# A change to a kernel

A Trainium2 kernel in Tile for eight cores. Each change is traced through the code before it is run; then its result is given, and at the end why.

## The reference

~~~python
import math
import jax, jax.numpy as jnp
from jax import lax
import numpy as np
D_MODEL = 1024
BATCH = 1
SEQ = 512
DEPTH = 2
N_META = 16
EXPAND = 2
D_INNER = EXPAND * D_MODEL
GLA_HEADS = 4
GLA_DK = D_INNER // 2
GLA_DV = D_INNER
GLA_HK = GLA_DK // GLA_HEADS
GLA_HV = GLA_DV // GLA_HEADS
GLA_RANK = 16
GLA_TAU = 16.0
GLA_CHUNK = 64
GLA_PROJ = 2 * GLA_DK + GLA_DV + D_INNER + GLA_RANK
DIFF_HEAD_DIM = 128
DIFF_HEADS = D_INNER // (2 * DIFF_HEAD_DIM)
DIFF_PROJ = 4 * D_INNER
DIFF_QBLOCK = 128
REL_BUCKETS = 32
REL_MAX_EXACT = 16
REL_MAX_DIST = 128
EPS = 1e-6
N_GLA = (DEPTH + 1) // 2
N_DIFF = DEPTH // 2
kernel_name = "hybrid_gla_diffattn_meta_trunk"
def rmsnorm(x, g):
    xf = x.astype(jnp.float32)
    y = xf * lax.rsqrt(jnp.mean(xf * xf, axis=-1, keepdims=True) + EPS)
    return (y * g.astype(jnp.float32)).astype(x.dtype)
def head_rms(o):
    return o * lax.rsqrt(jnp.mean(o * o, axis=-1, keepdims=True) + EPS)
def gla_chunk(S, inp):
    q, k, v, lg = inp
    c = q.shape[2]
    b = jnp.cumsum(lg, axis=2)
    causal = jnp.tril(jnp.ones((c, c), dtype=bool))
    rel = b[:, :, :, None, :] - b[:, :, None, :, :]
    decay = jnp.exp(jnp.where(causal[:, :, None], rel, -jnp.inf))
    attn = jnp.einsum('bhid,bhjd,bhijd->bhij', q, k, decay)
    o = (jnp.einsum('bhij,bhjv->bhiv', attn, v)
         + jnp.einsum('bhid,bhdv->bhiv', q * jnp.exp(b), S))
    b_last = b[:, :, -1:, :]
    S_new = (jnp.exp(b_last[:, :, 0, :])[..., None] * S
             + jnp.einsum('bhjd,bhjv->bhdv', k * jnp.exp(b_last - b), v))
    return S_new, o
def gla_branch(xn, w_in, w_gate_up, b_gate, gnorm, w_out):
    B, L, _ = xn.shape
    f32 = jnp.float32
    proj = xn @ w_in
    q, k, v, z, g_lr = jnp.split(
        proj, [GLA_DK, 2 * GLA_DK, 2 * GLA_DK + GLA_DV, 2 * GLA_DK + GLA_DV + D_INNER], axis=-1)
    lg = jax.nn.log_sigmoid((g_lr @ w_gate_up + b_gate).astype(f32)) / GLA_TAU
    def heads(t, hd):
        return t.astype(f32).reshape(B, L, GLA_HEADS, hd).transpose(0, 2, 1, 3)
    q = heads(q, GLA_HK) * (GLA_HK ** -0.5)
    k, lg, v = heads(k, GLA_HK), heads(lg, GLA_HK), heads(v, GLA_HV)
    S0 = jnp.zeros((B, GLA_HEADS, GLA_HK, GLA_HV), f32)
    S1, o_meta = gla_chunk(S0, (q[:, :, :N_META], k[:, :, :N_META],
                                v[:, :, :N_META], lg[:, :, :N_META]))
    n_chunks = (L - N_META) // GLA_CHUNK
    def chunks(t):
        t = t[:, :, N_META:]
        return jnp.moveaxis(t.reshape(B, GLA_HEADS, n_chunks, GLA_CHUNK, t.shape[-1]), 2, 0)
    _, o_real = lax.scan(gla_chunk, S1, (chunks(q), chunks(k), chunks(v), chunks(lg)))
    o_real = jnp.moveaxis(o_real, 0, 2).reshape(B, GLA_HEADS, L - N_META, GLA_HV)
    o = jnp.concatenate([o_meta, o_real], axis=2)
    o = head_rms(o.transpose(0, 2, 1, 3)).reshape(B, L, D_INNER) * gnorm.astype(f32)
    y = jax.nn.silu(z.astype(f32)) * o
    return (y.astype(xn.dtype) @ w_out)
def t5_bucket(n):
    nf = jnp.maximum(n, 1).astype(jnp.float32)
    large = REL_MAX_EXACT + (jnp.log(nf / REL_MAX_EXACT)
                             / math.log(REL_MAX_DIST / REL_MAX_EXACT)
                             * (REL_BUCKETS - REL_MAX_EXACT)).astype(jnp.int32)
    large = jnp.minimum(large, REL_BUCKETS - 1)
    return jnp.where(n < REL_MAX_EXACT, n, large)
def diff_branch(xn, w_in, lam_vecs, gnorm, w_out, rel_table, lambda_init):
    B, L, _ = xn.shape
    H, d = DIFF_HEADS, DIFF_HEAD_DIM
    f32 = jnp.float32
    proj = xn @ w_in
    q, k, v, z = jnp.split(proj, 4, axis=-1)
    lv = lam_vecs.astype(f32)
    lam = jnp.exp(jnp.sum(lv[0] * lv[1])) - jnp.exp(jnp.sum(lv[2] * lv[3])) + lambda_init
    n_blocks = -(-L // DIFF_QBLOCK)
    Lp = n_blocks * DIFF_QBLOCK
    pad = ((0, 0), (0, Lp - L), (0, 0))
    q = jnp.pad(q.astype(f32), pad).reshape(B, n_blocks, DIFF_QBLOCK, H, 2, d)
    q_blocks = q.transpose(1, 0, 3, 4, 2, 5)
    kh = jnp.pad(k.astype(f32), pad).reshape(B, Lp, H, 2, d).transpose(0, 2, 3, 1, 4)
    vh = jnp.pad(v.astype(f32), pad).reshape(B, Lp, H, 2 * d).transpose(0, 2, 1, 3)
    table = rel_table.astype(f32)
    kpos = jnp.arange(Lp, dtype=jnp.int32)
    scale = d ** -0.5
    def block(args):
        qb, start = args
        qpos = start + jnp.arange(DIFF_QBLOCK, dtype=jnp.int32)
        dist = qpos[:, None] - kpos[None, :]
        bias = jnp.moveaxis(table[t5_bucket(jnp.maximum(dist, 0))], -1, 0)
        s = jnp.einsum('bhpqd,bhpkd->bhpqk', qb, kh) * scale + bias[None, :, None]
        s = jnp.where(dist >= 0, s, -jnp.inf)
        p = jax.nn.softmax(s, axis=-1)
        a = p[:, :, 0] - lam * p[:, :, 1]
        return jnp.einsum('bhqk,bhkv->bhqv', a, vh)
    starts = jnp.arange(n_blocks, dtype=jnp.int32) * DIFF_QBLOCK
    o = lax.map(block, (q_blocks, starts))
    o = o.transpose(1, 0, 3, 2, 4).reshape(B, Lp, H, 2 * d)[:, :L]
    o = head_rms(o) * gnorm.astype(f32) * (1.0 - lambda_init)
    y = jax.nn.silu(z.astype(f32)) * o.reshape(B, L, D_INNER)
    return (y.astype(xn.dtype) @ w_out)
def setup_float32(seed: int = 0) -> dict:
    key = jax.random.key(0)
    ks = jax.random.split(key, 16)
    nrm = jax.random.normal
    f32 = jnp.float32
    return {
        "x": nrm(ks[0], (BATCH, SEQ, D_MODEL), f32),
        "meta": nrm(ks[1], (N_META, D_MODEL), f32),
        "g_norm": 1.0 + 0.02 * nrm(ks[2], (DEPTH, D_MODEL), f32),
        "gla_w_in": nrm(ks[3], (N_GLA, D_MODEL, GLA_PROJ), f32) * D_MODEL ** -0.5,
        "gla_w_gate_up": nrm(ks[4], (N_GLA, GLA_RANK, GLA_DK), f32) * GLA_RANK ** -0.5,
        "gla_b_gate": 0.1 * nrm(ks[5], (N_GLA, GLA_DK), f32),
        "gla_gnorm": 1.0 + 0.02 * nrm(ks[6], (N_GLA, D_INNER), f32),
        "gla_w_out": nrm(ks[7], (N_GLA, D_INNER, D_MODEL), f32) * D_INNER ** -0.5,
        "diff_w_in": nrm(ks[8], (N_DIFF, D_MODEL, DIFF_PROJ), f32) * D_MODEL ** -0.5,
        "diff_lam": 0.1 * nrm(ks[9], (N_DIFF, 4, DIFF_HEAD_DIM), f32),
        "diff_gnorm": 1.0 + 0.02 * nrm(ks[10], (N_DIFF, 2 * DIFF_HEAD_DIM), f32),
        "diff_w_out": nrm(ks[11], (N_DIFF, D_INNER, D_MODEL), f32) * D_INNER ** -0.5,
        "rel_bias": 0.5 * nrm(ks[12], (REL_BUCKETS, DIFF_HEADS), f32),
        "g_final": 1.0 + 0.02 * nrm(ks[13], (D_MODEL,), f32),
    }
def reference_float32(x, meta, g_norm, gla_w_in, gla_w_gate_up, gla_b_gate, gla_gnorm, gla_w_out,
              diff_w_in, diff_lam, diff_gnorm, diff_w_out, rel_bias, g_final):
    B = x.shape[0]
    h = jnp.concatenate([jnp.broadcast_to(meta.astype(x.dtype)[None], (B, N_META, D_MODEL)), x], axis=1)
    gi = 0
    di = 0
    for i in range(DEPTH):
        hn = rmsnorm(h, g_norm[i])
        if i % 2 == 0:
            y = gla_branch(hn, gla_w_in[gi], gla_w_gate_up[gi], gla_b_gate[gi],
                           gla_gnorm[gi], gla_w_out[gi])
            gi += 1
        else:
            lambda_init = 0.8 - 0.6 * math.exp(-0.3 * i)
            y = diff_branch(hn, diff_w_in[di], diff_lam[di], diff_gnorm[di], diff_w_out[di],
                            rel_bias, lambda_init)
            di += 1
        h = h + y.astype(h.dtype)
    return rmsnorm(h[:, N_META:], g_final)
_drawn_inputs = setup_float32
def setup_float32(seed=0):
    import zlib
    import numpy as np
    out = dict(_drawn_inputs(seed))
    spreads = {}
    factors = {'gla_gnorm': 4.768, 'diff_gnorm': 8.0, 'g_final': 2.746}
    for name, (base, spread) in spreads.items():
        noise = np.random.default_rng([zlib.crc32(name.encode()), seed]).standard_normal(out[name].shape)
        drawn = base * np.exp(spread * noise) if base else spread * noise
        out[name] = __import__('jax').numpy.asarray(drawn.astype(out[name].dtype))
    for name, factor in factors.items():
        out[name] = (out[name] * factor).astype(out[name].dtype)
    return out
def setup_inputs():
    return {k: jnp.asarray(v).astype(jnp.bfloat16) for k, v in setup_float32(0).items()}
def reference(**inputs):
    out = reference_float32(**{k: v.astype(jnp.float32) for k, v in inputs.items()})
    return jax.tree.map(lambda v: v.astype(jnp.bfloat16), out)
~~~

## The kernel

This version passes the check below. Parts that the changes do not touch are left out, as marked.

~~~python
import math
import numpy as np
import ml_dtypes
from concourse import mybir
import concourse.bass as bass
from concourse.replica_groups import get_cc_xor_peer_info
AF = mybir.ActivationFunctionType
OP = mybir.AluOpType
AX = mybir.AxisListType
BF = mybir.dt.bfloat16
F32 = mybir.dt.float32
U16 = mybir.dt.uint16
L = 528
TN = [16, 128, 128, 128, 128]
# ... lines 15 to 21 left out
ARRIVE = dict(xr1=3.1, xr0=3.1, small=3.9, xr2=5.2, vecs=3.1, vecb=5.3, wv=7.2, xr3=8.0, wq=9.4, xr4=10.2, wz=11.8,
              wk=13.3, wup=13.4, big=14.5, wo=16.1, f32c=16.3, eme=16.3, wk1=17.9, wv1=19.5, relb=19.5, oh=19.6, wq1=21.2,
# ... lines 24 to 58 left out
def _consts():
    p = np.arange(128)[:, None]
    c = np.arange(128)[None, :]
    ident = (p == c).astype(np.float32)
# ... lines 63 to 66 left out
    small = np.concatenate([ident, ones, sel, sel4], axis=1)
# ... lines 68 to 91 left out
class Graph:
    HOP = {"P": 0.17, "A": 0.19, "V": 0.17, "D": 0.0}
    def __init__(self):
        self.nodes, self.writers, self.cls, self.caps, self.ext = [], {}, {}, {}, {}
        self.order = {}
        self.bias = 0.0
    def pool(self, cls, tiles):
        self.caps[cls] = [(0.0, t) for t in tiles]
    ORDERED = ("E", "uq", "uk", "ps", "ms", "p", "dd", "aT")
    def buf(self, key, cls):
        if key not in self.cls:
# ... lines 103 to 117 left out
    def wants(self, n):
        ks = [k for k in n["w"] if k in self.cls]
        if n["eng"] == "P":
            for s in n["succ"]:
                ks += [k for k in self.nodes[s]["w"] if k in self.cls and k not in ks and self.cls[k] != "bank"]
        return ks
    def run(self, B):
        N = self.nodes
# ... lines 126 to 132 left out
        free_t = {"P": 0.0, "A": 0.0, "V": 0.0, "D": 0.0}
        done, left, plan, seen = {}, set(range(len(N))), [], {}
        while left:
            cand = []
            for i in left:
# ... lines 138 to 141 left out
                for d in n["deps"]:
                    same = N[d]["eng"] == n["eng"]
                    t = max(t, done[d] + (0.06 if same and n["eng"] != "P" else 0.0 if same else self.HOP[N[d]["eng"]]))
                for k in n["r"]:
                    t = max(t, self.ext.get(k, 0.0))
                    if self.cls.get(k) == "bank" and k in seen and seen[k][0] != n["eng"]:
# ... lines 148 to 151 left out
                for k in self.wants(n):
                    if k not in B:
                        c = self.cls[k]
                        j = need.get(c, 0)
                        fl = self.caps[c]
# ... lines 157 to 163 left out
            assert cand, "no buffer left: " + str({c: len(v) for c, v in self.caps.items() if not v}) + str([k for k in B if k in self.cls and self.cls[k] == "bank" and uses[k]])
            t0 = min(c[0] for c in cand)
            e = N[min(cand)[2]]["eng"]
            t, _, i = min((c for c in cand if N[c[2]]["eng"] == e and c[0] <= t0 + 0.05), key=lambda c: c[1])
            n = N[i]
            for k in self.wants(n):
                if k not in B:
                    fl = self.caps[self.cls[k]]
# ... lines 172 to 174 left out
            end = t + n["cost"] * (1.5 if n["eng"] == "P" and t < 11.0 else 1.0)
# ... lines 176 to 179 left out
            for k in n["r"]:
                if self.cls.get(k) == "bank":
# ... lines 182 to 185 left out
            for k in set(n["r"]) | set(n["w"]):
                if k in uses:
                    uses[k].discard(i)
                    if not uses[k]:
                        self.caps[self.cls[k]].append((max(done[j] for j in done if k in N[j]["r"] or k in N[j]["w"]) + 0.17, B[k]))
# ... lines 191 to 193 left out
def _act(n):
    return 0.06 + n / 1200.0
def _dve(n, rate=1):
    return 0.07 + n / (960.0 * rate)
def kernel(tc, ins, outs):
    nc = tc.nc
    V, S, P, T, SY = nc.vector, nc.scalar, nc.gpsimd, nc.tensor, nc.sync
# ... lines 201 to 205 left out
    d_eme = nc.inline_tensor(c_eme, name="cs_eme")
    d_oh = nc.inline_tensor(c_oh, name="cs_oh")
    d_toep = nc.dram_tensor("toep", [128 * 383], BF)
    G8 = [list(range(8))]
    g = Graph()
    B = {}
    ALL = list(range(NT))
    REAL = [1, 2, 3, 4]
    pool_cm = tc.sbuf_pool(name="sb", bufs=1)
    ps_cm = tc.psum_pool(name="ps", bufs=1)
    with pool_cm as sb, ps_cm as psp:
        def pool(cls, n, shape, dt):
            g.pool(cls, [sb.tile(shape, dt, name=f"{cls}_{i}") for i in range(n)])
        g.pool("bank", [psp.tile([128, 512], F32, name=f"bank{i}") for i in range(8)])
        pool("xn", 2, [128, 1024], BF)
        pool("junk", 2, [128, 1024], BF)
        pool("sg", 3, [128, 288], F32)
        pool("ab", 3, [128, 128], F32)
        pool("E", 2, [128, 9 * 128], BF)
        pool("uq", 3, [128, 8 * 128], BF)
# ... lines 226 to 232 stand in the diff
        pool("sr", 2, [128, 16], BF)
        pool("hs", 2, [128, 8, 32], BF)
        pool("hg", 2, [128, 8, 32], F32)
        pool("hn", 4, [128, 256], BF)
        pool("p", 4, [128, L], BF)
        pool("dd", 2, [128, 256], BF)
        pool("aT", 2, [128, 640], BF)
        pool("ob", 2, [32, 1024], BF)
        pool("st", 48, [128, 8], F32)
        small = sb.tile([128, 274], BF, name="small")
        ident = small[:, 0:128]
        ones = small[:, 128:256]
        sel = small[:, 256:272]
        sel4 = small[:, 272:274]
        big = sb.tile([128, 9 * 128 + 7 * 64], BF, name="big")
        Wd = big[:, 0:1152].rearrange("p (l t) -> p l t", l=9)
        mmask = big[:, 1152:1600]
        f32c = sb.tile([128, 144], BF, name="f32c")
        eme = sb.tile([128, 18], BF, name="eme")
        vecs = sb.tile([16, 128], BF, name="vecs")
        vecb = sb.tile([12, 128], BF, name="vecb")
        vT = sb.tile([128, 28], F32, name="vT")
        g0T, g1T, gfT = vT[:, 0:8], vT[:, 8:16], vT[:, 20:28]
        gg = sb.tile([128, 2], F32, name="gg")
        xr = [sb.tile([n, 1024], BF, name=f"xr{i}") for i, n in enumerate(TN)]
        xT = sb.tile([128, 8, L], BF, name="xT")
        wvg = sb.tile([128, 8, 272], BF, name="wvg")
# ... lines 260 to 266 stand in the diff
        relb = sb.tile([33, 1], BF, name="relb")
# ... lines 268 to 274 stand in the diff
        PR = [sb.tile([n, 48 if n == 16 else 576 + i * 128], BF, name=f"PR{i}") for i, n in enumerate(TN)]
        sT = sb.tile([128, 2, L], BF, name="sT")
        vt = [sb.tile([128, 256], BF, name=f"vt{i}") for i in ALL]
        lg = [sb.tile([128, 128], BF, name=f"lg{i}") for i in ALL]
        tot = [sb.tile([128, 1], F32, name=f"tot{i}") for i in ALL]
        kc = {i: sb.tile([128, TO[i - 1]], BF, name=f"kc{i}") for i in (2, 3, 4)}
        h1T = sb.tile([128, 8, 64], F32, name="h1T")
        k1T = sb.tile([128, 2, L], BF, name="k1T")
        v1 = [sb.tile([128, 256], BF, name=f"v1{i}") for i in ALL]
        s1T = sT
        lam = sb.tile([128, 1], F32, name="lam")
        bhi = sb.tile([128, 383], BF, name="bhi")
        bm = sb.tile([128, 256], BF, name="bm")
        R = [sb.tile([n, 1026], BF, name=f"R{i}") for i, n in enumerate(TN)]
        x1T = [sb.tile([128, 8 * n], BF, name=f"x1T{i}") for i, n in enumerate(TN)]
        R2 = {i: sb.tile([128, 1024], BF, name=f"RR{i}") for i in REAL}
        og = {i: sb.tile([128, 1024], BF, name=f"og{i}") for i in REAL}
        clock, issue = [0.0], [0.6]
        def load(key, dst, src_, nbytes):
            SY.dma_start(out=dst, in_=src_)
            issue[0] += 0.38
            clock[0] = max(clock[0], issue[0] + 0.2) + max(nbytes / 332e3, 0.02)
            g.ext[key] = max(g.ext.get(key, 0.0), clock[0] + 0.95)
        S.dma_start(out=vecs[0:16, :], in_=ins["g_norm"][:, :].rearrange("l (k p) -> (l k) p", p=128))
        pid_t = P.partition_id()
        P.dma_start(out=wvg[:, :, 0:256], in_=ins["gla_w_in"][0, :, bass.ds(pid_t * 256 + 2048, 256)].rearrange(
            "(k p) c -> p k c", p=128))
        S.preload_act_table_set("natural_log_exp_and_others")
        S.dma_start(out=vecb[0:2, :], in_=ins["gla_gnorm"][0, :].rearrange("(k p) -> k p", p=128))
# ... lines 304 to 309 stand in the diff
        load("xr2", xr[2][:], ins["x"][0, 128:256, :], 262144)
        win = ins["gla_w_in"]
        win1 = ins["diff_w_in"]
        load("wv", wvg[:, :, 256:272], win[0, :, 6144:6160].rearrange("(k p) c -> p k c", p=128), 150000)
        load("xr3", xr[3][:], ins["x"][0, 256:384, :], 262144)
        pid = SY.partition_id()
        issue[0] += 1.6
        def wload(k, src_, off):
            w = W[k][:]
            load(k, w, src_[0, :, off].rearrange("(k p) c -> p k c", p=128), 2048 * w.shape[2])
        wload("wq", win, bass.ds(pid * 128, 128))
        load("xr4", xr[4][:], ins["x"][0, 384:512, :], 262144)
        wload("wz", win, bass.ds(pid * 256 + 4096, 256))
        wload("wk", win, bass.ds(pid * 128 + 1024, 128))
        load("wup", wup[0:16, :], ins["gla_w_gate_up"][0, :, :], 4096)
        load("wup", wup[16:17, :], ins["gla_b_gate"][0:1, :], 256)
        load("big", big[:], d_big[:, :], 409600)
        load("wo", wo[:], ins["gla_w_out"][0, :, :].rearrange("(k p) c -> p k c", p=128), 524288)
        load("f32c", f32c[:], d_f32[:, :], 36864)
        load("eme", eme[:], d_eme[bass.ds(pid, 1), :, :].rearrange("o p c -> (o p) c"), 4608)
        wload("wk1", win1, bass.ds(pid * 256 + 2048, 256))
        wload("wv1", win1, bass.ds(pid * 256 + 4096, 256))
        load("relb", relb[0:32, :], ins["rel_bias"][:, :], 64)
        load("oh", oh[:], d_oh[:, :], 25000)
        wload("wq1", win1, bass.ds(pid * 256, 256))
        wload("wz1", win1, bass.ds(pid * 256 + 6144, 256))
        load("wo1", wo1[:], ins["diff_w_out"][0, :, :].rearrange("(k p) c -> p k c", p=128), 524288)
        load("lamv", lamv[:], ins["diff_lam"][0, :, :].unsqueeze(0).to_broadcast([128, 4, 128]), 131072)
# ... lines 338 to 344 stand in the diff
            b = B[key][:]
            return b if dt == F32 else b.bitcast(BF)
        def node(eng, cost, fn, r=(), w=(), pre=0.0, lat=0.0, **cls):
            for k, c in cls.items():
                g.buf(w[int(k[1:])], c)
            g.add(eng, cost, fn, r, w, pre, lat)
        def rms(key, src_key, src_fn, n, np_, w):
            def f1():
                S.activation(B[key][0:np_, 0:w] if w <= 8 else B[key][0:np_, 0:w], src_fn(), AF.Ln, scale=1.0 / n,
                             bias=epst[0:np_, :])
                S.activation(B[key][0:np_, 0:w], B[key][0:np_, 0:w], AF.Exp, scale=-0.5)
            node("A", 0.28, f1, [src_key], [key], b0="st32" if w > 8 else "st")
        pool("st32", 4, [128, 32], F32)
        def silu(pfx, src_key, dsts, src_fn, w, mul, wkey):
            k = pfx + "sg"
            t = lambda: B[k][:, 0:w]
            node("V", _dve(w), lambda: V.tensor_scalar(t(), src_fn(), -40.0, None, OP.max), [src_key], [k], b0="sg")
            prev = [k]
            for j, kw in enumerate((dict(scale=-1.0), dict(bias=1.0), dict(scale=-1.0))):
                kj = f"{k}{j}"
                node("A", _act(w), lambda kw=kw, j=j: S.activation(t(), t(), AF.Ln if j == 1 else AF.Exp, **kw),
# ... lines 366 to 368 left out
        for key, src_, a, b in (("vp", vecs, 0, 16), ("vq", vecb, 16, 28)):
            node("P", 0.05, lambda key=key, src_=src_, m=b - a: T.transpose(bk(key, BF)[:, 0:m], src_[:, :], ident[0:m, 0:m]),
                 ["small", "vecs" if a == 0 else "vecb"], [key], b0="bank")
            node("V", 0.1, lambda key=key, a=a, b=b: V.tensor_copy(vT[:, a:b], bk(key, BF)[:, 0:b - a]), [key],
                 ["vT" if a == 0 else "vU"])
        node("V", 0.08, lambda: V.tensor_scalar(gg[:], vT[:, 18:20], 1.0 - LAMBDA_INIT, None, OP.mult), ["vU"], ["gg"])
        CH = [(0, 144, (0, 1)), (144, 128, (2,)), (272, 128, (3,)), (400, 128, (4,))]
        def norm_x(i):
            n = TN[i]
            tl = f"{i}"
            def a():
                S.activation(B["junk" + tl][0:n, :], xr[i][:], AF.Square, accum_out=B["ssq" + tl][0:n, 0:1])
# ... lines 381 to 384 left out
            node("V" if on_v else "A", 1.2 if on_v else 1.05, av if on_v else a, ["xr" + tl], ["ssq" + tl, "junk" + tl],
                 b0="st", b1="junk")
            rms("r0" + tl, "ssq" + tl, lambda: B["ssq" + tl][0:n, 0:1], 1024, n, 1)
            node("V", 0.45, lambda: V.tensor_scalar(B["xn" + tl][0:n, :], xr[i][:], B["r0" + tl][0:n, 0:1], None, OP.mult),
                 ["xr" + tl, "r0" + tl], ["xn" + tl], b0="xn")
            for nm, ks in (("pt", range(6)), ("pu", (6, 7))):
                def b(nm=nm, ks=ks):
                    for j, k in enumerate(ks):
                        T.transpose(bk(nm + tl, BF)[:, j * 128:j * 128 + n], B["xn" + tl][0:n, k * 128:(k + 1) * 128],
                                    ident[0:n, 0:n])
                node("P", _pe(*[n] * len(ks)), b, ["small", "xn" + tl], [nm + tl], b0="bank")
            def c():
                V.tensor_tensor(out=xT[:, 0:6, TO[i]:TO[i] + n],
                                in0=bk("pt" + tl, BF).rearrange("p (k t) -> p k t", k=8)[:, 0:6, 0:n],
                                in1=g0T[:, 0:6].unsqueeze(2).to_broadcast([128, 6, n]), op=OP.mult)
            node("V", _dve(6 * n), c, ["pt" + tl, "vT"], ["xT" + tl])
            def d():
                for j, k in enumerate((6, 7)):
                    S.mul(xT[:, k, TO[i]:TO[i] + n], bk("pu" + tl, BF)[:, j * 128:j * 128 + n], g0T[:, k:k + 1])
            node("A", 2 * _act(n), d, ["pu" + tl, "vT"], ["xT" + tl])
        def proj_v(i):
            n = TN[i]
            key = f"pv{i}"
            def a():
                if i == 0:
                    for d in range(2):
                        for k in range(8):
                            T.matmul(bk(key)[:, 288 + d * n:288 + (d + 1) * n], lhsT=wvg[:, k, d * 128:(d + 1) * 128],
                                     rhs=xT[:, k, 0:n], start=k == 0, stop=k == 7)
                c0 = 256 if i == 0 else 0
                for k in range(8):
# ... lines 416 to 423 stand in the diff
            if i == 0:
                meta_v(vt[0], lambda: bk(key)[:, 288:320], [key], "vt0")
            else:
                node("A", _act(256), lambda: S.copy(vt[i][0:n, :], bk(key)[0:n, 0:256]), [key], [f"vt{i}"])
        def meta_v(dst, src_, r, w):
            node("A", _act(32), lambda: S.copy(B[w + "m"][:], src_()), r, [w + "m"], b0="mv")
            def a():
                for d in range(2):
                    T.transpose(bk(w + "n", BF)[0:16, d * 128:(d + 1) * 128], B[w + "m"][:, d * 16:(d + 1) * 16], ident)
            node("P", 0.14, a, [w + "m", "small"], [w + "n"], b0="bank")
            node("A", _act(256), lambda: S.copy(dst[0:16, :], bk(w + "n", BF)[0:16, 0:256]), [w + "n"], [w])
        def gates(i):
            n = TN[i]
            key, ka = f"gx{i}", f"ab{i}"
            node("P", _pe(128), lambda: T.matmul(bk(key)[0:n, 0:128], lhsT=glr[:, TO[i]:TO[i] + n], rhs=wup[:],
                                                 start=True, stop=True), [f"glr{i}", "wup"], [key], b0="bank")
            ab = lambda: B[ka][0:n, :]
            node("A", _act(128), lambda: S.activation(ab(), bk(key)[0:n, 0:128], AF.Abs), [key], [ka], b0="ab")
            node("A", _act(128), lambda: S.activation(ab(), ab(), AF.Exp, scale=-1.0), [ka], [ka + "e"])
            node("A", _act(128), lambda: S.activation(ab(), ab(), AF.Ln, bias=1.0), [ka, ka + "e"], [ka + "l"])
            node("V", _dve(128), lambda: V.scalar_tensor_tensor(
                out=lg[i][0:n, :], in0=bk(key)[0:n, 0:128], scalar=0.0, in1=ab(), op0=OP.min, op1=OP.subtract),
                [key, ka, ka + "l"], [f"lg{i}"])
        def proj_qk(c):
            o, wd, ts = CH[c]
            for nm in ("q", "k"):
                key = f"p{nm}{c}"
                def a(nm=nm, key=key):
                    for k in range(8):
                        T.matmul(bk(key)[:, 0:wd], lhsT=W["w" + nm][:, k, :], rhs=xT[:, k, o:o + wd], start=k == 0,
                                 stop=k == 7)
                node("P", _pe(*[wd] * 8), a, ["w" + nm] + [f"xT{i}" for i in ts], [key], b0="bank")
            node("A", _act(wd), lambda: S.mul(qT[:, o:o + wd], bk(f"pq{c}")[:, 0:wd], 1.0 / 16.0), [f"pq{c}"], [f"q{c}"])
            node("V", _dve(wd), lambda: V.tensor_copy(kT[:, o:o + wd], bk(f"pk{c}")[:, 0:wd]), [f"pk{c}"], [f"k{c}"])
        def proj2(key, w, c):
            o, wd, ts = CH[c]
            def a():
                for d in range(2):
                    for k in range(8):
                        T.matmul(bk(key)[:, d * wd:(d + 1) * wd], lhsT=W[w][:, k, d * 128:(d + 1) * 128],
                                 rhs=xT[:, k, o:o + wd], start=k == 0, stop=k == 7)
            node("P", _pe(*[wd] * 16), a, [w] + [f"xT{i}" for i in ts], [key], b0="bank")
# ... lines 466 to 476 left out
        Ev = lambda i: B[f"E{i}"][:, 0:9 * TN[i]].rearrange("p (l t) -> p l t", l=9)
        UQ = lambda i: B[f"uq{i}"][:, 0:8 * TN[i]].rearrange("p (l t) -> p l t", l=8)
        UK = lambda i: B[f"uk{i}"][:, 0:8 * TN[i]].rearrange("p (l t) -> p l t", l=8)
        def decay(i):
            n = TN[i]
            for a0, a1 in ((0, 4), (4, 8), (8, 9)):
                key = f"pd{i}{a0}"
                w = (a1 - a0) * n
                node("P", _pe(w), lambda a0=a0, a1=a1, key=key, w=w: T.matmul(
                    bk(key)[:, 0:w], lhsT=lg[i][0:n, :], rhs=Wd[0:n, a0:a1, 0:n], start=True, stop=True),
                    [f"lg{i}", "big"], [key], b0="bank")
                node("A", _act(w), lambda a0=a0, a1=a1, key=key, w=w: S.activation(
                    Ev(i)[:, a0:a1, :], bk(key)[:, 0:w].rearrange("p (l t) -> p l t", l=a1 - a0),
                    AF.Exp, scale=1.0 / 16.0), [key], [f"E{i}", f"E{i}_{a0}"], b0="E")
        def scale_qk(i):
            n = TN[i]
# ... lines 493 to 495 left out
                node("V", _dve(8 * n, 2), lambda U=U, a0=a0, src_=src_: V.tensor_tensor(
                    out=U(i), in0=Ev(i)[:, a0:a0 + 8, :], in1=src_[:, o:o + n].unsqueeze(1).to_broadcast([128, 8, n]),
                    op=OP.mult), [f"E{i}", f"E{i}_0", f"E{i}_4", f"E{i}_8", dep], [key], b0=key[:2])
            if 0 < i < 4:
                node("V", 0.08, lambda: V.tensor_copy(tot[i][:], Ev(i)[:, 0, n - 1:n]), [f"E{i}", f"E{i}_0"], [f"tot{i}"])
# ... lines 501 to 508 left out
        def gram(i):
            n = TN[i]
# ... lines 511 to 514 left out
            l0 = levs[0]
            nl = len(levs) * h
            kd, kg, ks, kp = f"dg{i}", f"gp{i}", f"so{i}", f"ps{i}"
            ps = lambda a, b: B[kp][0:n, a:b]
            node("P", _pe(n), lambda: T.matmul(bk(kd)[0:n, 0:n], lhsT=kT[:, o:o + n], rhs=qT[:, o:o + n],
                                               start=True, stop=True), [f"q{c}", f"k{c}"], [kd], b0="bank")
            node("V", _dve(n), lambda: V.tensor_tensor(out=ps(0, n), in0=bk(kd)[0:n, 0:n],
                                                       in1=ident[0:n, 0:n], op=OP.mult), [kd], [kp], b0="ps")
            def b():
                for l in levs:
                    s = LEV[l]
                    rhs = UQ(i)[:, l + 1, :].rearrange("p (b two s) -> p b two s", two=2, s=s)[:, :, 1, :]
                    T.matmul(bk(kg)[0:n, (l - l0) * h:(l - l0 + 1) * h], lhsT=UK(i)[:, l, :], rhs=rhs, start=True, stop=True)
            node("P", _pe(*[h] * len(levs)), b, [f"uq{i}", f"uk{i}"], [kg], b0="bank")
            def m():
                f3 = lambda x: x.rearrange("p (l t) -> p l t", t=h)
                V.tensor_tensor(out=f3(ps(n, n + nl)), in0=f3(bk(kg)[0:n, 0:nl]),
                                in1=mmask[0:n, :].rearrange("p (l t) -> p l t", l=7)[:, l0:7, 0:h], op=OP.mult)
            node("V", _dve(nl), m, [kg, "big"], [kp], b0="ps")
            if i:
# ... lines 535 to 540 stand in the diff
                def e():
                    S.copy(B[kp][0:16, 576:704], bk(ks)[0:16, 0:n])
                    if i > 1:
                        S.copy(B[kp][:, 704:576 + i * n], bk(ks)[:, n:i * n])
                node("A", _act(n) + (_act((i - 1) * n) if i > 1 else 0), e, [ks], [kp], b0="ps")
            w = 48 if i == 0 else 576 + i * 128
            def x():
                src_ = B[kp][0:n, 0:w]
                for arm in tc.SwitchCoreId([mybir.EngineType.Pool], n=128):
                    peer = get_cc_xor_peer_info(arm.logical, 1)
                    cc.remote_dma(PR[i][:], src_, remote_sem=cs[18 + i], pid=peer.peer_pid, routing_id=peer.peer_routing_id,
                                  dma_engine_mask=peer.peer_dma_mask)
                inc = bin(peer.peer_dma_mask).count("1")
                cc.wait_inc(cs[18 + i], inc, acquire=[PR[i][:]])
            node("D", w / 1500.0, x, [kp], [f"PR{i}"], pre=0.7, lat=0.4)
            node("V", _dve(w, 2), lambda: V.tensor_tensor(out=B[f"ms{i}"][0:n, 0:w], in0=B[kp][0:n, 0:w], in1=PR[i][:],
                                                         op=OP.add), [kp, f"PR{i}"], [f"ms{i}"], b0="ms")
        def gla_out(i):
            n = TN[i]
            h = n // 2
            c = chunk(i)
            levs = [l for l in range(7) if 2 * LEV[l] <= n]
            ko = f"o{i}"
            ms = lambda a, b, nj=n: B[f"ms{i}"][0:nj, a:b]
            def a():
                for d in range(2):
# ... lines 567 to 573 stand in the diff
                        s = LEV[l]
                        T.matmul(oc.rearrange("p (b two s) -> p b two s", two=2, s=s)[:, :, 1, :],
                                 lhsT=vt[i][0:n, cs_], rhs=ms(n + j * h, n + (j + 1) * h), start=False, stop=l == 6)
            node("P", _pe(*([n] * (2 * i + 2) + [h] * 14)), a,
                 [f"vt{J}" for J in range(i + 1)] + [f"ms{i}"], [ko], b0="bank")
            out_proj(i, 0, ko, f"s{c}", wo, "wo", R[i], i)
        def out_proj(i, layer, ko, skey, w, wkey, dst, sem):
            n = TN[i]
            o = TO[i]
            q = f"{layer}{i}"
            s_ = (sT, s1T)[layer]
            o3 = lambda: bk(ko)[:, 0:2 * n].rearrange("p (c t) -> p c t", c=2)
            t3 = lambda k: B[k][:, 0:2 * n].rearrange("p (c t) -> p c t", c=2)
            node("A", _act(2 * n), lambda: S.activation(t3("osq" + q), o3(), AF.Square), [ko], ["osq" + q], b0="y")
            node("V", _dve(2 * n), lambda: V.tensor_tensor(out=t3("y" + q), in0=o3(), in1=s_[:, :, o:o + n], op=OP.mult),
                 [ko, skey], ["y" + q], b0="y")
            def b():
                for c in range(2):
                    T.matmul(bk("sq" + q)[0:n, 0:1], lhsT=t3("osq" + q)[:, c], rhs=ones[:, 0:1], start=c == 0, stop=c == 1)
            node("P", 0.1, b, ["osq" + q], ["sq" + q], b0="bank")
# ... lines 594 to 604 left out
            for hf in range(2):
                key = f"pw{q}{hf}"
                def d(hf=hf, key=key):
                    for c in range(2):
                        T.matmul(bk(key)[0:n, :], lhsT=t3("y" + q)[:, c], rhs=w[:, c, hf * 512:(hf + 1) * 512],
                                 start=c == 0, stop=c == 1)
                node("P", _pe(512, 512), d, ["y" + q, wkey], [key], b0="bank")
                dst_ = lambda hf=hf: pb()[0:n, hf * 512:(hf + 1) * 512]
                src_ = lambda key=key: bk(key)[0:n, :]
                if layer == 0:
                    fn = (lambda dst_=dst_, src_=src_: S.copy(dst_(), src_())) if hf == 0 else \
                         (lambda dst_=dst_, src_=src_: V.tensor_copy(dst_(), src_()))
                else:
                    fn = (lambda dst_=dst_, src_=src_: S.mul(dst_(), src_(), B["r3" + q][0:n, 0:1])) if hf == 0 else \
                         (lambda dst_=dst_, src_=src_: V.tensor_scalar(dst_(), src_(), B["r3" + q][0:n, 0:1], None, OP.mult))
                node("A" if hf == 0 else "V", _act(512) if hf == 0 else _dve(512), fn, [key] + rk, ["Pb" + q], b0="Pb")
            def x():
                inc = cc.remote_dma_broadcast_einops(dst[:], pb()[0:n, 0:1026 - 2 * layer], remote_sem=cs[sem],
                                                     rearrange="R (S t) f -> S (R t) f")
                cc.wait_inc(cs[sem], inc, acquire=[dst[:]])
            node("D", 0.73 if n == 128 else 0.1, x, ["Pb" + q], [("R" if layer == 0 else "RR") + str(i)], pre=0.55, lat=0.3)
        def post(i):
            n = TN[i]
# ... lines 628 to 632 left out
            def a():
                for c in range(2):
                    T.matmul(bk("qs" + t)[0:n, 0:1], lhsT=fpm, rhs=R[i][:, 1024 + c:1025 + c], start=c == 0, stop=c == 1)
            node("P", 0.1, a, ["R" + t, "f32c"], ["qs" + t], b0="bank")
            rms("r1" + t, "qs" + t, lambda: bk("qs" + t)[0:n, 0:1], 512, n, 1)
            node("V", 0.09, lambda: V.tensor_scalar(B["sr" + t][0:n, 0:m], sl, B["r1" + t][0:n, 0:1], None, OP.mult),
                 ["r1" + t], ["sr" + t], b0="sr")
            h3 = lambda: bk("ph" + t)[:, 0:8 * m].rearrange("p (k t) -> p k t", k=8)
            def b():
                for k in range(8):
                    T.matmul(bk("ph" + t)[:, k * m:(k + 1) * m], lhsT=xr[i][:, k * 128:(k + 1) * 128], rhs=em,
                             start=True, stop=False)
                    T.matmul(bk("ph" + t)[:, k * m:(k + 1) * m], lhsT=R[i][:, k * 128:(k + 1) * 128],
                             rhs=B["sr" + t][0:n, 0:m], start=False, stop=True)
            node("P", 0.5, b, ["sr" + t, "eme", "R" + t], ["ph" + t], b0="bank")
            node("A", _act(8 * m), lambda: S.activation(B["hs" + t][:, :, 0:m], h3(), AF.Square), ["ph" + t], ["hs" + t],
                 b0="hs")
            node("V", _dve(8 * m), lambda: V.tensor_tensor(
                out=B["hg" + t][:, :, 0:m], in0=h3(), in1=g1T.unsqueeze(2).to_broadcast([128, 8, m]), op=OP.mult),
                ["ph" + t], ["hg" + t], b0="hg")
            tail_norm(m, t, "hs" + t, "hg" + t, True)
            def x():
                inc = cc.remote_dma_broadcast_einops(x1T[i][:].rearrange("p (r f) -> p r f", r=8), B["hn" + t][:, 0:8 * m],
                                                     remote_sem=cs[5 + i], repeat="R p f -> S p R f")
                cc.wait_inc(cs[5 + i], inc, acquire=[x1T[i][:]])
            node("D", 0.73 if n == 128 else 0.1, x, ["hn" + t], ["x1T" + t], pre=0.55, lat=0.3)
            if i:
                node("A", _act(8 * m), lambda: S.copy(h1T[:, :, (i - 1) * 16:i * 16], h3()), ["ph" + t], ["h1T" + t])
        def tail_norm(m, t, ks, kg, tk):
            def c():
                for k in range(8):
                    T.matmul(bk("p2" + t)[:, 0:m], lhsT=ones, rhs=B[ks][:, k, 0:m], start=k == 0, stop=k == 7)
            node("P", 0.25, c, [ks], ["p2" + t], b0="bank")
# ... lines 666 to 668 left out
            node("V", _dve(8 * m), lambda: V.tensor_tensor(
                out=dst(), in0=B[kg][:, :, 0:m],
                in1=B["r2" + t][:, 0:m].unsqueeze(1).to_broadcast([128, 8, m]), op=OP.mult),
                ["r2" + t, kg], ["hn" + t], b0="hn")
        def prep():
            node("V", 0.6, lambda: V.tensor_tensor(
                out=B["lp"][:, 0:256].rearrange("p (a b) -> p a b", a=2), in0=lamv[:, 0:4:2, :], in1=lamv[:, 1:4:2, :],
                op=OP.mult), ["lamv"], ["lp"], b0="sg")
            node("V", 0.35, lambda: V.tensor_reduce(
                out=B["ls"][:, 0:2], in_=B["lp"][:, 0:256].rearrange("p (a b) -> p a b", a=2), axis=AX.X, op=OP.add),
                ["lp"], ["ls"], b0="st")
            node("A", 0.1, lambda: S.activation(B["ls"][:, 0:2], B["ls"][:, 0:2], AF.Exp), ["ls"], ["lse"])
# ... lines 681 to 684 left out
            node("V", 0.1, lambda: V.tensor_copy(relw[:], relb[:].to_broadcast([33, 128])), ["relb"], ["relw"])
            node("P", 0.2, lambda: T.matmul(bk("pbias")[:, 0:383], lhsT=relw[:], rhs=oh[:], start=True, stop=True),
                 ["relw", "oh"], ["pbias"], b0="bank")
            node("A", _act(383), lambda: S.copy(bhi[:], bk("pbias")[:, 0:383]), ["pbias"], ["bhi"])
# ... lines 689 to 693 left out
        def proj1(i):
            n = TN[i]
# ... lines 696 to 699 left out
            def qkz(nm):
                def a():
                    for c in range(2):
                        for k in range(8):
                            T.matmul(bk(nm + "b" + t)[:, c * n:(c + 1) * n], lhsT=W["w" + nm + "1"][:, k, c * 128:(c + 1) * 128],
                                     rhs=xk[k], start=k == 0, stop=k == 7)
                node("P", _pe(*[n] * 16), a, ["x1T" + t, "w" + nm + "1"], [nm + "b" + t], b0="bank")
            qkz("k")
            node("A", _act(2 * n), lambda: S.copy(k1T[:, :, o:o + n], two("kb" + t)), ["kb" + t], ["k1" + t])
            if i:
                qkz("q")
                node("V", _dve(2 * n), lambda: V.tensor_scalar(q1T[:, :, o:o + n], two("qb" + t), scale, None, OP.mult),
                     ["qb" + t], ["q1" + t])
            def v():
                if i == 0:
                    for d in range(2):
                        for k in range(8):
                            T.matmul(bk("vb" + t)[:, d * n:(d + 1) * n], lhsT=W["wv1"][:, k, d * 128:(d + 1) * 128],
                                     rhs=xk[k], start=k == 0, stop=k == 7)
                    return
                for k in range(8):
                    T.matmul(bk("vb" + t)[0:n, 0:256], lhsT=xk[k], rhs=W["wv1"][:, k, :], start=k == 0, stop=k == 7)
            node("P", 0.48 if i == 0 else _pe(*[256] * 8), v, ["x1T" + t, "wv1"], ["vb" + t], b0="bank")
            if i == 0:
                meta_v(v1[0], lambda: bk("vb0")[:, 0:32], ["vb0"], "v10")
            else:
                node("A", _act(256), lambda: S.copy(v1[i][0:n, :], bk("vb" + t)[0:n, 0:256]), ["vb" + t], ["v1" + t])
# ... lines 727 to 733 left out
        def scores(i):
# ... lines 735 to 739 left out
            for j in range(2):
                st = f"st{i}{j}"
                sk = [f"sc{i}{j}{si}" for si in range(len(segs))]
                for si, (a, b) in enumerate(segs):
                    ba = max(a, o - 128, 0)
                    c0 = ba - (o - 128)
                    def f(si=si, a=a, b=b, ba=ba, c0=c0, j=j, sk=sk):
                        sp = bk(sk[si])
                        T.matmul(sp[:, 0:b - a], lhsT=q1T[:, j, o:o + n], rhs=k1T[:, j, a:b], start=True, stop=False)
                        T.matmul(sp[:, ba - a:b - a], lhsT=ident, rhs=bm[:, c0:c0 + b - ba], start=False, stop=True)
                    node("P", _pe(b - a, b - ba), f, ["q1" + t, "bm"] + [f"k1{J}" for J in range(i + 1)], [sk[si]], b0="bank")
                    node("V", _dve(b - a), lambda si=si, a=a, b=b, st=st, sk=sk: V.tensor_reduce(
                        out=B[st][:, si:si + 1], in_=bk(sk[si])[:, 0:b - a], axis=AX.X, op=OP.max, negate=True),
                        [sk[si]], [st], b0="st")
                if len(segs) > 1:
                    node("V", 0.08, lambda st=st: V.tensor_tensor(
                        out=B[st][:, 0:1], in0=B[st][:, 0:1], in1=B[st][:, 1:2], op=OP.min), [st], [st + "m"])
                else:
                    g.writers[st + "m"] = g.writers[st]
                for si, (a, b) in enumerate(segs):
                    node("A", _act(b - a), lambda si=si, a=a, b=b, st=st, sk=sk, j=j: S.activation(
                        B[f"pr{i}{j}"][:, a:b], bk(sk[si])[:, 0:b - a], AF.Exp, bias=B[st][:, 0:1],
                        accum_out=B[st][:, 4 + si:5 + si]), [sk[si], st, st + "m"], [f"pr{i}{j}", st + "x"], b0="p")
                def rec(st=st, j=j):
                    s = B[st]
                    if len(segs) > 1:
                        V.tensor_tensor(out=s[:, 4:5], in0=s[:, 4:5], in1=s[:, 5:6], op=OP.add)
                    V.reciprocal(s[:, 6:7], s[:, 4:5])
                    if j:
                        V.tensor_scalar(B[f"dd{i}"][:, 128:256], ident, s[:, 6:7], lam[:], OP.mult, OP.mult)
                    else:
                        V.tensor_scalar(B[f"dd{i}"][:, 0:128], ident, s[:, 6:7], None, OP.mult)
                node("V", 0.3, rec, [st, st + "x"] + (["lam"] if j else []), [f"dd{i}"], b0="dd")
        def attend(i):
            n = 128
            t = f"{i}"
            nb = i + 1
            grp = [(0, min(nb, 4))] + ([(4, nb)] if nb > 4 else [])
            for gi, (a, b) in enumerate(grp):
# ... lines 779 to 785 stand in the diff
                node("P", _pe(*[n] * (2 * (b - a))), f, [f"pr{i}0", f"pr{i}1", f"dd{i}"], [key], b0="bank")
                if a == 0:
                    node("A", _act(n), lambda key=key: S.copy(B["aT" + t][0:16, 0:n], bk(key)[0:16, 0:n]), [key],
                         ["aT" + t], b0="aT")
                    a = 1
                a0 = 0 if gi == 0 else 4
                eng = "V" if gi == 1 or i == 1 else "A"
                node(eng, _act((b - a) * n), lambda a=a, b=b, key=key, a0=a0, eng=eng: (S.copy if eng == "A" else V.tensor_copy)(
                    B["aT" + t][:, a * n:b * n], bk(key)[:, (a - a0) * n:(b - a0) * n]), [key], ["aT" + t], b0="aT")
            ko = f"oo{i}"
# ... lines 796 to 802 stand in the diff
            out_proj(i, 1, ko, "s1" + t, wo1, "wo1", R2[i], 9 + i)
        def final(u, tiles):
            m = 16 * len(tiles)
            t = f"f{u}"
            for e, i in enumerate(tiles):
                def a(i=i, e=e):
                    for k in range(8):
                        T.matmul(bk("ph" + t)[:, k * m + e * 16:k * m + e * 16 + 16], lhsT=R2[i][:, k * 128:(k + 1) * 128],
                                 rhs=sel, start=True, stop=True)
                node("P", 0.25, a, [f"RR{i}"], ["ph" + t], b0="bank")
            h0 = (tiles[0] - 1) * 16
            kt = lambda x: x.rearrange("p (k t) -> p k t", k=8)
            node("V", _dve(8 * m), lambda: V.tensor_tensor(
                out=B["h2" + t][:, :, 0:m], in0=kt(bk("ph" + t)[:, 0:8 * m]), in1=h1T[:, :, h0:h0 + m], op=OP.add),
                ["ph" + t] + [f"h1T{i}" for i in tiles], ["h2" + t], b0="h2")
            node("A", _act(8 * m), lambda: S.activation(B["hs" + t][:, :, 0:m], B["h2" + t][:, :, 0:m], AF.Square),
                 ["h2" + t], ["hs" + t], b0="hs")
            node("V", _dve(8 * m), lambda: V.tensor_tensor(
                out=kt(B["hn" + t][:, 0:8 * m]), in0=B["h2" + t][:, :, 0:m],
                in1=gfT.unsqueeze(2).to_broadcast([128, 8, m]), op=OP.mult), ["h2" + t], ["hn" + t], b0="hn")
            def c():
                for k in range(8):
                    T.matmul(bk("p2" + t)[0:m, 0:1], lhsT=B["hs" + t][:, k, 0:m], rhs=ones[:, 0:1], start=k == 0, stop=k == 7)
            node("P", 0.25, c, ["hs" + t], ["p2" + t], b0="bank")
            rms("r2" + t, "p2" + t, lambda: bk("p2" + t)[0:m, 0:1], 1024, m, 1)
            for q in range(2):
                def b(q=q):
                    for k in range(4):
                        kk = q * 4 + k
                        T.transpose(bk(f"po{t}{q}", BF)[0:m, k * 128:(k + 1) * 128], B["hn" + t][:, kk * m:(kk + 1) * m], ident)
                node("P", 0.3, b, ["hn" + t], [f"po{t}{q}"], b0="bank")
                dst = lambda q=q: B["ob" + t][0:m, q * 512:(q + 1) * 512]
                src_ = lambda q=q: bk(f"po{t}{q}", BF)[0:m, 0:512]
                if q == 0:
                    node("A", _act(512), lambda: S.mul(dst(0), src_(0), B["r2" + t][0:m, 0:1]),
                         [f"po{t}0", "r2" + t], ["ob" + t], b0="ob")
                else:
                    node("V", _dve(512), lambda: V.tensor_scalar(dst(1), src_(1), B["r2" + t][0:m, 0:1], None, OP.mult),
                         [f"po{t}1", "r2" + t], ["ob" + t], b0="ob")
            for e, i in enumerate(tiles):
                def x(e=e, i=i):
                    inc = cc.remote_dma_broadcast_einops(og[i][:], B["ob" + t][e * 16:e * 16 + 16, :], remote_sem=cs[13 + i],
                                                         repeat="R t f -> S (R t) f")
# ... lines 846 to 861 left out
        for i in ALL:
            g.bias = BIAS0[i]
            decay(i)
            scale_qk(i)
            gram(i)
            gla_out(i)
            post(i)
        for i in ALL:
            g.bias = BIAS1[i]
            proj1(i)
        for i in REAL:
            g.bias = BIAS1[i]
            scores(i)
            attend(i)
        for u, tiles in enumerate(((1, 2), (3,), (4,))):
            g.bias = BIASF[u]
            final(u, tiles)
        ET = mybir.EngineType
        cc_cm = tc.collective(
            replica_groups=G8, sems=23,
# ... lines 882 to 885 stand in the diff
~~~

## The check

Each version is built for the chip and then run in the instruction-level simulator with its race detector on. The run must end, and the outputs must be finite and agree with the reference within bounds. A version can fail by a data race, a semaphore race, a deadlock, NaN or inf, wrong values, a read of memory that it has not written, or a refusal by the build. The simulator fills memory that was never written with NaN and refuses most reads of bytes that still belong to an earlier tile. Tile gives a tile its slot at its first write; tiles of one tag take their slots in the order in which the code first writes them, while other ready work may be reordered; a deadlock over slots is found when the kernel is built.

## Change 1, to the kernel above

~~~diff
--- before.py
+++ after.py
@@ -226,7 +226,7 @@
         pool("uk", 4, [128, 8 * 128], BF)
         pool("ps", 2, [128, 1088], BF)
         pool("ms", 2, [128, 1088], BF)
-        pool("gt", 3, [128, 16], BF)
+        pool("gt", 3, [128, 128], BF)
         pool("mv", 2, [128, 32], BF)
         pool("y", 6, [128, 256], BF)
         pool("Pb", 3, [128, 1026], BF)
@@ -260,7 +260,8 @@
         W = {k: sb.tile([128, 8, 256], BF, name=k) for k in ("wz", "wq1", "wk1", "wv1", "wz1")}
         W["wq"] = sb.tile([128, 8, 128], BF, name="wq")
         W["wk"] = sb.tile([128, 8, 128], BF, name="wk")
-        wup = sb.tile([17, 128], BF, name="wup")
+        warm = sb.tile([128, 512], BF, name="warm")
+        wup = sb.tile([128, 128], BF, name="wup")
         wo = sb.tile([128, 2, 1024], BF, name="wo")
         wo1 = sb.tile([128, 2, 1024], BF, name="wo1")
         lamv = sb.tile([128, 4, 128], BF, name="lamv")
@@ -268,7 +269,7 @@
         relw = sb.tile([33, 128], BF, name="relw")
         oh = sb.tile([33, 383], BF, name="oh")
         epst = sb.tile([128, 1], F32, name="epst")
-        glr = sb.tile([17, L], BF, name="glr")
+        glr = sb.tile([128, L], BF, name="glr")
         qT = sb.tile([128, L], BF, name="qT")
         kT = sb.tile([128, L], BF, name="kT")
         q1T = sb.tile([128, 2, L], BF, name="q1T")
@@ -304,6 +305,7 @@
         S.dma_start(out=vecb[2:4, :], in_=ins["diff_gnorm"][0, :].rearrange("(k p) -> k p", p=128))
         S.dma_start(out=vecb[4:12, :], in_=ins["g_final"][:].rearrange("(k p) -> k p", p=128))
         g.ext["vecs"], g.ext["vecb"], g.ext["wv"] = 3.0, 5.3, 7.2
+        P.memset(wup[:], 0.0)
         load("xr1", xr[1][:], ins["x"][0, 0:128, :], 262144)
         load("xr0", xr[0][:], ins["meta"][:, :], 32768)
         load("small", small[:], d_small[:, :], 70000)
@@ -338,7 +340,15 @@
         g.ext.update(ARRIVE)
         V.memset(epst[:], EPS)
         P.memset(relb[32:33, :], 1.0)
-        P.memset(glr[:], 1.0)
+        V.memset(warm[:], 0.0)
+        P.memset(glr[:], 0.0)
+        P.memset(glr[0:17, :], 1.0)
+        P.memset(vt[0][:], 0.0)
+        P.memset(v1[0][:], 0.0)
+        for c in range(2):
+            P.memset(g.caps["aT"][c][1][:, 0:128], 0.0)
+        for c in range(3):
+            P.memset(g.caps["gt"][c][1][:], 0.0)
         for c in range(2):
             P.memset(g.caps["ps"][c][1][:, 576:704], 0.0)
         def bk(key, dt=F32):
@@ -416,8 +426,8 @@
                     T.matmul(bk(key)[0:n, c0:272], lhsT=xT[:, k, TO[i]:TO[i] + n], rhs=wvg[:, k, c0:272],
                              start=k == 0, stop=k == 7)
             node("P", 0.72 if i == 0 else _pe(*[272] * 8), a, ["wv", f"xT{i}"], [key], b0="bank")
-            node("A", _act(16), lambda: S.copy(B[f"gt{i}"][0:n, :], bk(key)[0:n, 256:272]), [key], [f"gt{i}"], b0="gt")
-            node("P", 0.07, lambda: T.transpose(bk(f"gu{i}", BF)[0:16, 0:n], B[f"gt{i}"][0:n, :], ident[0:n, 0:n]),
+            node("A", _act(16), lambda: S.copy(B[f"gt{i}"][0:n, 0:16], bk(key)[0:n, 256:272]), [key], [f"gt{i}"], b0="gt")
+            node("P", 0.07, lambda: T.transpose(bk(f"gu{i}", BF)[:, 0:n], B[f"gt{i}"][0:n, :], ident[0:n, 0:n]),
                  [f"gt{i}", "small"], [f"gu{i}"], b0="bank")
             node("V", _dve(n), lambda: V.tensor_copy(glr[0:16, TO[i]:TO[i] + n], bk(f"gu{i}", BF)[0:16, 0:n]), [f"gu{i}"],
                  [f"glr{i}"])
@@ -535,6 +545,7 @@
                 def s_():
                     for J in range(i):
                         nj = TN[J]
+                        nj = 128 if i >= 3 else TN[J]
                         lh = UK(i - 1)[:, 7, :] if J == i - 1 else kc[i][:, TO[J]:TO[J] + nj]
                         T.matmul(bk(ks)[0:nj, J * n:(J + 1) * n], lhsT=lh, rhs=UQ(i)[:, 0, :], start=True, stop=True)
                 node("P", _pe(*[n] * i), s_, [f"uq{i}", f"uk{i-1}"] + ([f"kc{i}"] if i >= 2 else []), [ks], b0="bank")
@@ -567,7 +578,7 @@
                     cs_ = slice(d * 128, (d + 1) * 128)
                     oc = bk(ko)[:, d * n:(d + 1) * n]
                     for J in range(i):
-                        T.matmul(oc, lhsT=vt[J][0:TN[J], cs_], rhs=ms(576 + J * n, 576 + (J + 1) * n, TN[J]),
+                        T.matmul(oc, lhsT=vt[J][:, cs_], rhs=ms(576 + J * n, 576 + (J + 1) * n),
                                  start=J == 0, stop=False)
                     T.matmul(oc, lhsT=vt[i][0:n, cs_], rhs=ms(0, n), start=i == 0, stop=False)
                     for j, l in enumerate(levs):
@@ -779,7 +790,7 @@
                 key = f"at{i}{gi}"
                 def f(a=a, b=b, key=key):
                     for J in range(a, b):
-                        nj = TN[J]
+                        nj = 128
                         for j in range(2):
                             T.matmul(bk(key)[0:nj, (J - a) * n:(J - a + 1) * n], lhsT=B[f"pr{i}{j}"][:, TO[J]:TO[J] + nj],
                                      rhs=B[f"dd{i}"][:, j * 128:(j + 1) * 128], start=j == 0, stop=j == 1)
@@ -796,7 +807,7 @@
             def av():
                 for c in range(2):
                     for J in range(nb):
-                        nj = TN[J]
+                        nj = 128
                         T.matmul(bk(ko)[:, c * n:(c + 1) * n], lhsT=v1[J][0:nj, c * 128:(c + 1) * 128],
                                  rhs=B["aT" + t][0:nj, J * n:(J + 1) * n], start=J == 0, stop=J == i)
             node("P", _pe(*[n] * (2 * nb)), av, ["aT" + t] + [f"v1{J}" for J in range(nb)], [ko], b0="bank")
@@ -882,4 +893,6 @@
             shared_outs=[t[:] for t in R + PR + list(R2.values()) + list(og.values()) + x1T])
         with cc_cm as cc, tc.manual_schedule(engines={ET.PE, ET.Activation, ET.DVE}):
             cs = list(cc.sems)
+            for _ in range(10):
+                T.matmul(g.caps["bank"][7][1][:], lhsT=warm[:, 0:128], rhs=warm[:], start=True, stop=True)
             g.run(B)
~~~

### Trace

1. Hunks, in diff order.
- `pool("gt", 3, ...)`: tile grows from [128,16] to [128,128] BF.
- `warm`: new [128,512] BF tile. `wup`: 17 to 128 partitions.
- `glr`: 17 to 128 partitions.
- `P.memset(wup[:], 0.0)` stands before the loads.
- New memsets: `warm` on V; `glr` (all zero, then rows 0:17 one), `vt[0]`, `v1[0]`, two `aT` tiles (cols 0:128) and three `gt` tiles on P.
- Gate transpose: copy into `[0:n, 0:16]`, transpose of all 128 columns into `gu[:, 0:n]`.
- `s_()`: `nj = 128 if i >= 3`.
- `gla_out`: K=128 for every earlier tile J.
- `attend`: `nj = 128` twice.
- Ten matmuls into bank 7 before `g.run(B)`.

2. Space. `wup` and `glr` cost the same bytes per partition as before, because only the partition count rose. `gt` goes from 96 to 768 B, and `warm` adds 1024 B: about 1.7 KB more. The printed tiles come to roughly 196 KB in decimal bytes (weights 24.6 K in `W`, `R` 10.3 K, `xr` 10.2 K, and so on). The `h2` pool is in left-out lines and should add a couple of KB. The usable limit is about 208 KiB, or 212,992 B. The gap is well above 5 KiB, so space is not at risk.

3. `wup`. Are rows 17:128 zero and rows 0:17 the loaded ones? `P.memset(wup[:], 0.0)` is in program order before `load("wup", wup[0:16, :], ...)` and `load("wup", wup[16:17, :], ...)`. The overlap is a write after a write between Pool and a DMA; Tile orders it with semaphores. The memset waits on no later work, so no cycle arises.

4. `glr`. Both memsets are on P and start at partition 0. The second overwrites rows 0:17, each Q7 core handling its own 16 partitions both times. `V.tensor_copy(glr[0:16, ...])` later replaces rows 0:16, leaving row 16 at one for the bias and 17:128 at zero. The gate matmul `lhsT=glr[:, TO[i]:TO[i]+n], rhs=wup[:]` now has K=128 on both sides; the extra rows add 0·0. The value is unchanged and nothing unwritten is read.

5. `gt`. Could the transpose read NaN in columns 16:128? `g.caps["gt"][c][1]` for c = 0, 1, 2 names all three tiles, before `g.run` hands any out. The only printed writer afterwards is `S.copy(B[f"gt{i}"][0:n, 0:16], ...)`. So columns 16:128 remain zero across slot reuse. Shapes: for i=0, input [16,128] with `ident[0:16,0:16]` gives [128,16]; for i=1..4, [128,128] gives [128,128]. Output is BF as the input is, and n is even, so the transpose writes whole words. V reads rows 0:16 only.

6. `s_()`. Does J=0 with width 128 run past `kc`? The shape is `TO[i-1]`. With `TN` = 16, 128, ..., `TO` is 0, 16, 144, 272, 400, as the `CH` offsets show. kc3 is 144 wide and kc4 is 272, so columns 0:128 are inside. kc2 is only 16 wide, but i=2 keeps `TN[J]`; the same holds at i=1. Are columns 16:128 of kc3 written by then? The node lists `kc{i}`, and the J=1 trip reads `kc[3][:, 16:144]` under the same dependency. The `kc` producers are in left-out lines, but that J=1 access already needs those columns. Output fills `bk(ks)[0:128, 0:128]`; `e()` copies only rows 0:16 of that block into `ps`, and the other blocks are as before. Rows 16:128 there are junk that nobody reads.

7. `gla_out`, J=0, i=1..4. `ms(576, 704)` now gives rows 0:128 by default, since n=128. Are rows 16:128 defined? `P.memset(g.caps["ps"][c][1][:, 576:704], 0.0)` zeroes both `ps` tiles. The writers of `ps` are columns 0:128, then 128:576 (7·64=448), then rows 0:16 of 576:704, then 704 upward. For i=0, the tile ends at column 48. So those rows remain zero through reuse. `x()` sends `B[kp][0:n, 0:w]` to the peer, so `PR` also holds zeros there, and `ms` = 0+0. The other operand, `vt[0][:, cs_]`, has rows 16:128 from `P.memset(vt[0][:], 0.0)`, and `meta_v` writes only `dst[0:16, :]`. The product is 0·0, finite. For i=0 the J loop is empty and `vt[i][0:n]` is used as before.

8. `attend`, first matmul. J=0 takes `B["pr.."][:, 0:128]`. For i=1, keys run to 144, so columns 0:128 lie in the written segment; for i=4, the last trip J=4 reads 400:528, the tile's end. The node depends on both `pr` keys and `dd`, and J=1 reads 16:144 under the same keys. The segment bounds themselves are left out. M=128 in the bank is legal; `S.copy(B["aT"+t][0:16, 0:n], ...)` keeps 16 rows of it.

9. `attend`, second matmul. `aT[0:128, 0:128]` for J=0: rows 16:128 were zeroed in both tiles, and the other copies start at `a * n` with a=1 or a=4, hence at column 128 or later. Zeros survive both reuses. `v1[0]` is zeroed the same way and refilled in rows 0:16 only. The accumulation gains zero terms.

10. Warm matmuls. `warm` is written by `V.memset(warm[:], 0.0)` before PE reads it. M=128, N=512, fp32: one full bank. Could this clash with a later owner of bank 7? The next writer is a PE node with `start=True`, or a transpose; the Trainium skill states that MATMULs start and complete in program order, and that the flag of the first matmul clears the bits of the bank's written quadrants, so the leftover zeros have no effect. V or A reads bank 7 only after that PE node, a dependency Tile tracks. PE waits only on a V instruction issued before the manual region, so there is no cycle. `g.caps["bank"][7]` exists, since all 8 tiles are still listed.

11. Engine rules. Every new Pool memset targets SBUF, never PSUM. No remote DMA semaphore or count changes, and the node costs and keys stay the same, so the plan of `g.run` is the same. Extra Pool work only delays the queue.

12. Weighing. The riskiest new access is J=0 in `gla_out`, which reads rows 16:128 of `ms`; the memset of `ps[:, 576:704]` on both cores of the pair, with `vt[0]` zeroed, closes it. No fault was found; the forecast is that the check passes, with the left-out `kc` and segment lines as the residual doubt.

Verdict before the run: it passes the check (chance of passing: 92 in 100).

### Result

The version passed the check.

## Why change 1 passed

A near version gave wrong values:

~~~text
AssertionError: relative error 1.939572e-01 > 2e-2
assert 0.19395721304301988 < 0.02
~~~

From that version to this one:

~~~diff
--- before.py
+++ after.py
@@ -306,4 +306,5 @@
         S.dma_start(out=vecb[4:12, :], in_=ins["g_final"][:].rearrange("(k p) -> k p", p=128))
         g.ext["vecs"], g.ext["vecb"], g.ext["wv"] = 3.0, 5.3, 7.2
+        P.memset(wup[:], 0.0)
         load("xr1", xr[1][:], ins["x"][0, 0:128, :], 262144)
         load("xr0", xr[0][:], ins["meta"][:, :], 32768)
@@ -343,5 +344,4 @@
         P.memset(glr[:], 0.0)
         P.memset(glr[0:17, :], 1.0)
-        P.memset(wup[:], 0.0)
         P.memset(vt[0][:], 0.0)
         P.memset(v1[0][:], 0.0)
~~~

The easiest place to break was the order of the `wup` zero fill against the loads. `P.memset(wup[:], 0.0)` covers all 128 partitions, rows 0:17 included, and `load("wup", wup[0:16, :], ...)` and `load("wup", wup[16:17, :], ...)` fill those same rows. Tile keeps overlapping writes in the order in which the code writes them, so the last writer in the code wins. In this version the memset stands before both loads, so the gate weights and `b_gate` land on top of the zeros.

The near version had the memset after `P.memset(glr[0:17, :], 1.0)`, past both loads. It was ordered just as well, and it wiped the weights: every `gx` product became zero and every log gate the same constant. That is finite and race-free, which fits the message's `relative error 1.939572e-01 > 2e-2`.

The other zero-filled operands hold because their added rows or columns are zeroed once and later writers stay clear of them: `glr[0:16, ...]`, `gt[0:n, 0:16]`, rows 0:16 of `vt[0]`, `v1[0]` and the first 128 `aT` columns, and `ps[:, 576:704]`, zeroed already in the passing kernel. The rule that decides the case, the last write in program order, comes from the code and from Tile's dependency tracking.

On a chip. No chip run of this version is shown, and a pass in the simulator leaves that open.

The trace in hindsight. The forecast was right. Step 3 decided it: it quoted the memset ahead of both loads and asked whether rows 0:17 end up loaded. Step 12 ranked `ms` rows 16:128 as riskiest; the run that failed was over `wup`. The numbers of step 2 hold: 3 tiles of 32 B become 3 of 256 B, 672 B more, and with 1024 B that is 1696 B; `W` is 5·4096 + 2·2048 = 24,576 B. Steps 2, 6 and 8 rested partly on left-out lines; the pass settles that the build fits and that the `kc` and `pr` columns read were written.

To carry over. When a tile is widened and zero-filled so that an operand can use all its partitions, check that the fill stands before every load of the same rows: a fill after them is ordered without a race and silently erases the data.
